# A change to a kernel

A Trainium2 kernel in Tile for eight cores. Each change is traced through the code before it is run; then its result is given, and at the end why.

## The inputs

From the reference program:

~~~python
D_MODEL = 1024
BATCH = 1
SEQ = 512
DEPTH = 1
N_HEADS_ATTN = 8
HEAD_DIM = 64
V_DIM = 2 * HEAD_DIM
QK_WIDTH = N_HEADS_ATTN * 2 * HEAD_DIM
ATTN_WIDTH = N_HEADS_ATTN * V_DIM
Q_BLOCK = 128
N_BUCKETS = 32
MAX_DISTANCE = 128
CONV_WIDTH = D_MODEL
CONV_K = 3
IN_SPLITS = (QK_WIDTH, 2 * QK_WIDTH, 2 * QK_WIDTH + ATTN_WIDTH,
             2 * QK_WIDTH + ATTN_WIDTH + CONV_WIDTH,
             2 * QK_WIDTH + ATTN_WIDTH + 2 * CONV_WIDTH,
             2 * QK_WIDTH + ATTN_WIDTH + 3 * CONV_WIDTH,
             2 * QK_WIDTH + ATTN_WIDTH + 3 * CONV_WIDTH + D_MODEL)
IN_COLS = 2 * QK_WIDTH + ATTN_WIDTH + 3 * CONV_WIDTH + 2 * D_MODEL
N_GROUPS = 4
EXPERTS_PER_GROUP = 8
N_EXPERTS = N_GROUPS * EXPERTS_PER_GROUP
TOP_K_IN_GROUP = 2
D_EXPERT = 512
EXPERT_BLOCK = 128
LN_EPS = 1e-5
DN_ALPHA = (2 * DEPTH) ** 0.25
DN_BETA = (8 * DEPTH) ** -0.25
kernel_name = "hybrid_diffattn_shortconv_hmoe_deepnorm"
_drawn_inputs = setup_float32
def setup_float32(seed: int = 0) -> dict:
    key = jax.random.key(0)
    ks = jax.random.split(key, 24)
    def nrm(k, shape, scale):
        return jax.random.normal(k, shape, jnp.float32) * scale
    L, D = DEPTH, D_MODEL
    return {
        "x": nrm(ks[0], (BATCH, SEQ, D), 1.0),
        "ln0_g": 1.0 + nrm(ks[1], (D,), 0.02),
        "ln0_b": nrm(ks[2], (D,), 0.02),
        "rel_table": nrm(ks[3], (N_BUCKETS, N_HEADS_ATTN), 0.5),
        "w_in": nrm(ks[4], (L, D, IN_COLS), D ** -0.5),
        "gate_b": nrm(ks[5], (L, 2, D), 0.1),
        "lam_vecs": nrm(ks[6], (L, 4, HEAD_DIM), 0.1),
        "subln_g": 1.0 + nrm(ks[7], (L, V_DIM), 0.02),
        "w_attn_proj": nrm(ks[8], (L, ATTN_WIDTH, D), ATTN_WIDTH ** -0.5),
        "conv_w": nrm(ks[9], (L, CONV_K, CONV_WIDTH), CONV_K ** -0.5),
        "w_conv_proj": nrm(ks[10], (L, CONV_WIDTH, D), CONV_WIDTH ** -0.5),
        "w_out": nrm(ks[11], (L, D, D), D ** -0.5 * DN_BETA),
        "ln1_g": 1.0 + nrm(ks[12], (L, D), 0.02),
        "ln1_b": nrm(ks[13], (L, D), 0.02),
        "w_rg": nrm(ks[14], (L, D, N_GROUPS), D ** -0.5),
        "b_rg": nrm(ks[15], (L, N_GROUPS), 0.01),
        "w_re": nrm(ks[16], (L, D, N_EXPERTS), D ** -0.5),
        "b_re": nrm(ks[17], (L, N_EXPERTS), 0.01),
        "w1": nrm(ks[18], (L, N_EXPERTS, D, D_EXPERT), D ** -0.5),
        "w3": nrm(ks[19], (L, N_EXPERTS, D, D_EXPERT), D ** -0.5),
        "w2": nrm(ks[20], (L, N_EXPERTS, D_EXPERT, D), D_EXPERT ** -0.5 * DN_BETA),
        "ln2_g": 1.0 + nrm(ks[21], (L, D), 0.02),
        "ln2_b": nrm(ks[22], (L, D), 0.02),
    }
def setup_float32(seed=0):
    import zlib
    import numpy as np
    out = dict(_drawn_inputs(seed))
    spreads = {}
    factors = {'gate_b': 3.258,
     'subln_g': 8.0,
     'b_rg': 192.974,
     'b_re': 21.298,
     'ln2_g': 20.432,
     'ln2_b': 21.196}
    for name, (base, spread) in spreads.items():
        noise = np.random.default_rng([zlib.crc32(name.encode()), seed]).standard_normal(out[name].shape)
        drawn = base * np.exp(spread * noise) if base else spread * noise
        out[name] = __import__('jax').numpy.asarray(drawn.astype(out[name].dtype))
    for name, factor in factors.items():
        out[name] = (out[name] * factor).astype(out[name].dtype)
    return out
def setup_inputs():
    return {k: jnp.asarray(v).astype(jnp.bfloat16) for k, v in setup_float32(0).items()}
~~~

## The kernel

This version passes the check below. Parts that the changes do not touch are left out, as marked.

~~~python
import numpy as np
import ml_dtypes
import concourse.bass as bass
from concourse import mybir
BF = mybir.dt.bfloat16
F32 = mybir.dt.float32
ALU = mybir.AluOpType
AF = mybir.ActivationFunctionType
AX = mybir.AxisListType
ALPHA = 2.0 ** 0.25
# ... lines 11 to 17 stand in the diff
        rel = 511 - u
        if rel < 0:
            oh[32, u] = 1.0
            continue
        if rel < 16:
            b = rel
        else:
            v = np.float32(np.log(np.float32(rel) / np.float32(16))) / np.float32(np.log(8.0)) * np.float32(16)
            b = min(16 + int(v), 31)
        oh[b, u] = 1.0
    return oh
def _constants():
    cb = np.zeros((128, 512), np.float32)
    cb[:, 0:128] = np.eye(128)
    cb[:, 128:256] = np.eye(128)[::-1]
    cb[:, 256:384] = np.triu(np.ones((128, 128)), 1)
    cb[:, 384:512] = 1.0
    cf = np.zeros((128, 128 + 128 + 16), np.float32)
    cf[:, 0:128] = np.eye(128)
    i = np.arange(128)
    cf[:, 128:256] = 0.5 * ((i[:, None] % 64) == (i[None, :] % 64))
    cf[:, 256:272] = np.tile(np.arange(4) * 128.0 + 1.0, 4)[None, :]
    return cb.astype(ml_dtypes.bfloat16), cf
def kernel(tc, ins, outs):
    nc = tc.nc
    x = ins["x"]
    w_in = ins["w_in"]
    out = outs[0]
    pid = nc.sync.partition_id()
    cb_np, cf_np = _constants()
    cb_d = nc.inline_tensor(cb_np, name="k_cb")
    cf_d = nc.inline_tensor(cf_np, name="k_cf")
    oh_d = nc.inline_tensor(_bucket_onehot().astype(ml_dtypes.bfloat16), name="k_oh")
    vs = np.zeros((12, 6, 128), np.float32)
    for k in range(6):
        vs[2 * k, k, 0:64] = 1.0
        vs[2 * k + 1, k, 64:128] = 1.0
    vs_d = nc.inline_tensor(vs.astype(ml_dtypes.bfloat16), name="k_vs")
# ... lines 56 to 63 stand in the diff
        def bulk_dma(out, in_, depth=2):
            d = nc.sync.dma_start(out=out, in_=in_)
            if len(bulk) >= depth:
# ... lines 67 to 103 stand in the diff
        pairm = cf[:, 128:256]
        gofs = cf[:, 256:272]
        iota1t = sp.tile([128, 512], F32, name="iota1t")
        iota1 = iota1t[:]
        vrows = sp.tile([12, 512], BF, name="vrows")
        for k, ap in enumerate([ins["ln0_g"][:], ins["ln0_b"][:], ins["ln1_g"][0, :], ins["ln1_b"][0, :], ins["ln2_g"][0, :], ins["ln2_b"][0, :]]):
            nc.gpsimd.dma_start(out=vrows[2 * k:2 * k + 2, :], in_=ap.rearrange("(h c) -> h c", h=2))
        vsel = sp.tile([12, 6, 128], BF, name="vsel")
# ... lines 112 to 118 stand in the diff
        brow = sp.tile([1, 36], BF, name="brow")
        nc.gpsimd.dma_start(out=brow[:, 0:4], in_=ins["b_rg"][0:1, :])
        nc.gpsimd.dma_start(out=brow[:, 4:36], in_=ins["b_re"][0:1, :])
        def big(nm, key, tag):
            t = wp.tile([128, 8, 1024], BF, name=nm, tag=tag)
            for k in range(2):
                bulk_dma(t[:, 4 * k:4 * k + 4, :], ins[key][0, k * 512:(k + 1) * 512, :].rearrange("(c p) n -> p c n", p=128))
            return t
        wcp = big("wcp", "w_conv_proj", "wcp")
        wap = big("wap", "w_attn_proj", "wap")
        wot = big("wot", "w_out", "wot")
        w13 = []
        w2s = []
        for e in range(4):
            a = wp.tile([128, 2, 8, 512], BF, name=f"w13_{e}", tag=("w13a", "w13b", "wap", "win")[e])
            if e % 2 == 0:
                w2t = wp.tile([128, 2, 4, 1024], BF, name=f"w2_{e}", tag=("w2a", "wcp")[e // 2])
            b = w2t[:, e % 2, :, :]
            bulk_dma(a[:, 0, :, :], ins["w1"][0, bass.ds(pid + e * 8, 1), :, :].rearrange("e (c p) n -> p (e c) n", p=128))
            bulk_dma(a[:, 1, :, :], ins["w3"][0, bass.ds(pid + e * 8, 1), :, :].rearrange("e (c p) n -> p (e c) n", p=128))
            bulk_dma(b, ins["w2"][0, bass.ds(pid + e * 8, 1), :, :].rearrange("e (c p) n -> p (e c) n", p=128))
            w13.append(a)
            w2s.append(b)
        def vec_ps(k):
# ... lines 143 to 163 stand in the diff
        nc.vector.tensor_scalar(out=hgb[:], in0=par[:, 33:35], scalar1=0.5, scalar2=None, op0=ALU.mult)
        cw = par[:, 35:38]
        vps = mm_ps()
        vps2 = mm_ps()
        nc.tensor.matmul(vps[0:1, :], lhsT=tab[:, :], rhs=oh[:, 0:512], start=True, stop=True)
        nc.tensor.matmul(vps2[0:1, 0:128], lhsT=tab[:, :], rhs=oh[:, 512:640], start=True, stop=True)
        vec = sp.tile([1, 640], BF, name="vec")
        nc.vector.tensor_copy(vec[:, 0:512], vps[0:1, :])
        nc.vector.tensor_copy(vec[:, 512:640], vps2[0:1, 0:128])
        nc.scalar.dma_start(out=vec_d[:, :], in_=vec[:])
        hank = sp.tile([128, 512], BF, name="hank")
        nc.scalar.dma_start(out=hank[:], in_=bass.AP(vec_d, 0, [[1, 128], [1, 512]]))
        lp = sp.tile([128, 2, 64], F32, name="lp")
        lv = lamv[:].rearrange("p (a b) d -> p a b d", b=2)
        nc.vector.tensor_tensor(out=lp[:], in0=lv[:, :, 0, :], in1=lv[:, :, 1, :], op=ALU.mult)
        ls = sp.tile([128, 2], F32, name="ls")
        nc.vector.tensor_reduce(out=ls[:], in_=lp[:], axis=AX.X, op=ALU.add)
        le = sp.tile([128, 2], F32, name="le")
        nc.scalar.activation(out=le[:], in_=ls[:], func=AF.Exp)
# ... lines 183 to 237 stand in the diff
                nc.vector.tensor_reduce(out=nm[:], in_=sps[:, :n], axis=AX.X, op=ALU.max, negate=True)
                e = rp.tile([128, 512], BF, name=f"e{hh}", bufs=2)
                l = rp.tile([128, 1], F32, name=f"l{hh}")
# ... lines 241 to 299 stand in the diff
        def ln_stats(src, name):
            st = rp.tile([128, 6], F32, name=name + "st")
            nc.vector.bn_stats(out=st[:], in_=src)
            mv = rp.tile([128, 3], F32, name=name + "mv")
            nc.vector.bn_aggr(out=mv[:, 0:2], in_=st[:])
            nc.vector.tensor_tensor(out=mv[:, 2:3], in0=mv[:, 0:1], in1=mv[:, 0:1], op=ALU.mult)
            ps = mm_ps()
            nc.tensor.matmul(ps[:, 0:3], lhsT=pairm, rhs=mv[:], start=True, stop=True)
            mm = rp.tile([128, 3], F32, name=name + "mm")
            nc.vector.tensor_copy(mm[:], ps[:, 0:3])
            t = rp.tile([128, 1], F32, name=name + "t")
            nc.vector.scalar_tensor_tensor(out=t[:], in0=mm[:, 0:1], scalar=mm[:, 0:1], in1=mm[:, 2:3], op0=ALU.mult, op1=ALU.subtract)
            nc.vector.tensor_tensor(out=t[:], in0=mm[:, 1:2], in1=t[:], op=ALU.subtract)
            rs = rp.tile([128, 1], F32, name=name + "rs")
            rsqrt(rs[:], t[:], EPS)
            return mm, rs
        mm0, rs0 = ln_stats(xo[:], "l0")
        res0 = sp.tile([128, 512], F32, name="res0")
        nc.vector.tensor_scalar(out=res0[:], in0=xo[:], scalar1=mm0[:, 0:1], scalar2=rs0[:], op0=ALU.subtract, op1=ALU.mult)
        nc.vector.tensor_tensor(out=res0[:], in0=res0[:], in1=vec_ps(0)[:], op=ALU.mult)
        nc.vector.tensor_tensor(out=res0[:], in0=res0[:], in1=vec_ps(1)[:], op=ALU.add)
        nc.gpsimd.tensor_scalar(out=res0[:], in0=res0[:], scalar1=ALPHA, scalar2=None, op0=ALU.mult)
        wrf = sp.tile([128, 8, 36], F32, name="wrf")
        nc.gpsimd.tensor_copy(wrf[:], wrb[:])
        b1f = rp.tile([128, 8, 64], F32, name="b1f", tag="th", bufs=2)
        nc.gpsimd.tensor_copy(b1f[:], b1c[:].unsqueeze(2).to_broadcast([128, 8, 64]))
        browf = sp.tile([1, 36], F32, name="browf")
        nc.vector.tensor_copy(browf[:], brow[:])
        onef = sp.tile([1, 64], F32, name="onef")
        nc.vector.memset(onef[:], 1.0)
        cps = mm_ps()
        for c in range(8):
            nc.tensor.matmul(cps[:64, 0:36], lhsT=b1f[:, c, :], rhs=wrf[:, c, :], start=(c == 0), stop=False)
        nc.tensor.matmul(cps[:64, 0:36], lhsT=onef[:], rhs=browf[:], start=False, stop=True)
        rconst = sp.tile([64, 36], F32, name="rconst")
        nc.vector.tensor_copy(rconst[:], cps[:64, 0:36])
        wrg = sp.tile([128, 8, 36], F32, name="wrg", tag="oh")
        nc.vector.tensor_tensor(out=wrg[:], in0=wrf[:], in1=g1c[:].unsqueeze(2).to_broadcast([128, 8, 36]), op=ALU.mult)
        pso = mm_ps()
        psy = mm_ps()
        for j in range(8):
            for r in range(8):
                nc.tensor.matmul(psy[:, j * 64:(j + 1) * 64], lhsT=wcp[:, r, j * 128:(j + 1) * 128], rhs=rcv1[:, r, 2, :], start=(r == 0), stop=(r == 7))
        for j in range(8):
            for r in range(8):
                nc.tensor.matmul(pso[:, j * 64:(j + 1) * 64], lhsT=wap[:, r, j * 128:(j + 1) * 128], rhs=rcv2[:, r, :], start=(r == 0), stop=(r == 7))
        ym = rp.tile([128, 8, 64], F32, name="ym", tag="th", bufs=2)
        nc.vector.tensor_tensor(out=ym[:], in0=psy[:].rearrange("p (j t) -> p j t", j=8), in1=rcv1[:, :, 1, :], op=ALU.mult)
        om = rp.tile([128, 8, 64], F32, name="om", tag="slu", bufs=2)
        nc.vector.tensor_tensor(out=om[:], in0=pso[:].rearrange("p (j t) -> p j t", j=8), in1=rcv1[:, :, 0, :], op=ALU.mult)
        mT = sp.tile([128, 8, 64], BF, name="mT")
        nc.vector.tensor_tensor(out=mT[:], in0=om[:], in1=ym[:], op=ALU.add)
        psm = mm_ps()
        for r in range(8):
            for h in range(2):
                nc.tensor.matmul(psm[h * 64:(h + 1) * 64, :], lhsT=mT[:, r, :], rhs=wot[:, r, h * 512:(h + 1) * 512], start=(r == 0), stop=(r == 7))
        tln = sp.tile([128, 512], F32, name="tln", tag="F1")
        nc.vector.tensor_tensor(out=tln[:], in0=psm[:], in1=res0[:], op=ALU.add)
        mm1, rs1 = ln_stats(tln[:], "l1")
        n1b = sp.tile([128, 512], BF, name="n1b")
        nc.vector.tensor_scalar(out=n1b[:], in0=tln[:], scalar1=mm1[:, 0:1], scalar2=rs1[:], op0=ALU.subtract, op1=ALU.mult)
        n1f = sp.tile([128, 512], F32, name="n1f", tag="F3")
        nc.vector.tensor_scalar(out=n1f[:], in0=tln[:], scalar1=mm1[:, 0:1], scalar2=rs1[:], op0=ALU.subtract, op1=ALU.mult)
        H = sp.tile([128, 4, 1024], BF, name="H", tag="A8")
        Wl = sp.tile([128, 4, 4], F32, name="Wl")
        wsd = sp.tile([64, 8, 4], F32, name="wsd")
        tpf = mm_ps()
        for c in range(4):
            nc.tensor.transpose(tpf[:, c * 128:(c + 1) * 128], n1f[:, c * 128:(c + 1) * 128], identf)
        n1T = sp.tile([128, 4, 2, 64], F32, name="n1T", tag="F2")
        nc.scalar.copy(out=n1T[:], in_=tpf[:].rearrange("p (c h t) -> p c h t", c=4, h=2))
        lgp = mm_ps()
        for k in range(8):
            h, c = k // 4, k % 4
            nc.tensor.matmul(lgp[:64, 0:36], lhsT=n1T[:, c, h, :], rhs=wrg[:, k, :], start=(k == 0), stop=(k == 7))
        lg = sp.tile([64, 36], F32, name="lg")
        nc.vector.tensor_tensor(out=lg[:], in0=lgp[:64, 0:36], in1=rconst[:], op=ALU.add)
        ngm = sp.tile([64, 1], F32, name="ngm")
        nc.vector.tensor_reduce(out=ngm[:], in_=lg[:, 0:4], axis=AX.X, op=ALU.max, negate=True)
        eg = sp.tile([64, 4], F32, name="eg")
        gsum = sp.tile([64, 1], F32, name="gsum")
        nc.scalar.activation(out=eg[:], in_=lg[:, 0:4], func=AF.Exp, bias=ngm[:], accum_out=gsum[:])
        pen = sp.tile([64, 4], F32, name="pen")
        nc.vector.tensor_scalar(out=pen[:], in0=lg[:, 0:4], scalar1=ngm[:], scalar2=0.0, op0=ALU.add, op1=ALU.is_lt)
        em = sp.tile([64, 4, 8], F32, name="em")
        nc.vector.scalar_tensor_tensor(out=em[:], in0=pen[:].unsqueeze(2).to_broadcast([64, 4, 8]), scalar=-1e30, in1=lg[:, 4:36].rearrange("p (g s) -> p g s", g=4), op0=ALU.mult, op1=ALU.add)
# ... lines 386 to 390 left out
        nc.scalar.activation(out=ee[:], in_=em[:], func=AF.Exp, bias=nm1[:])
# ... lines 392 to 398 left out
        with tc.collective(replica_groups=GROUPS, shared_outs=[H[:], Wl[:]], sems=2) as cc:
            s1, s2 = cc.sems
            i1 = 0
            for h in range(2):
                i1 += cc.remote_dma_broadcast_einops(H[:, :, h * 512:(h + 1) * 512], n1b[h * 64:(h + 1) * 64, :], remote_sem=s1, repeat="R (a b) c -> S (R a) b c", sizes={"a": 16, "b": 4})
            i2 = cc.remote_dma_broadcast_einops(Wl[:], wsd[:], remote_sem=s2, rearrange="R (a b) S c -> S (R a) b c", sizes={"a": 16, "b": 4})
            cc.wait_inc(s2, i2, acquire=[Wl[:]])
            cc.wait_inc(s1, i1, acquire=[H[:]])
# ... lines 407 to 409 left out
        pos = mm_ps()
# ... lines 411 to 415 left out
        nc.vector.tensor_tensor(out=sl[:], in0=pos[:, 0:16], in1=gofs, op=ALU.add)
        nc.vector.tensor_tensor(out=sl[:], in0=sl[:], in1=I2, op=ALU.mult)
        slot = sp.tile([128, 4], F32, name="slot")
        nc.vector.tensor_reduce(out=slot[:], in_=sl[:].rearrange("p (b g) -> p b g", g=4), axis=AX.X, op=ALU.add)
        wsum = sp.tile([128, 4], F32, name="wsum")
        nc.vector.tensor_reduce(out=wsum[:], in_=Wl[:], axis=AX.X, op=ALU.add)
        wsb = sp.tile([128, 4], BF, name="wsb")
        nc.vector.tensor_copy(wsb[:], wsum[:])
        P = sp.tile([128, 4, 512], BF, name="P", tag="P4")
        for b in range(4):
            nc.vector.tensor_scalar(out=P[:, b, :], in0=iota1, scalar1=slot[:, b:b + 1], scalar2=None, op0=ALU.is_equal)
        XT = sp.tile([128, 8, 512], BF, name="XT", tag="B8")
        for c in range(8):
            ps = mm_ps()
            for b in range(4):
                nc.tensor.matmul(ps[:], lhsT=H[:, b, c * 128:(c + 1) * 128], rhs=P[:, b, :], start=(b == 0), stop=(b == 3))
            if c % 2 == 0:
                nc.scalar.activation(out=XT[:, c, :], in_=ps[:], func=AF.Identity, scale=g1c[:, c:c + 1], bias=b1c[:, c:c + 1])
            else:
                nc.vector.tensor_scalar(out=XT[:, c, :], in0=ps[:], scalar1=g1c[:, c:c + 1], scalar2=b1c[:, c:c + 1], op0=ALU.mult, op1=ALU.add)
        gps = mm_ps()
# ... lines 437 to 441 left out
        GT = sp.tile([128, 4, 512], BF, name="GT", tag="G4")
        for e in range(4):
            tp = tp_ps([128, 512])
            for b in range(4):
                nc.tensor.transpose(tp[:, b * 128:(b + 1) * 128], P[:, b, e * 128:(e + 1) * 128], ident)
            nc.vector.tensor_copy(GT[:, e, :], tp[:])
        res1 = sp.tile([128, 512], F32, name="res1")
        nc.vector.tensor_tensor(out=res1[:], in0=n1f[:], in1=vec_ps(2)[:], op=ALU.mult)
        nc.vector.tensor_tensor(out=res1[:], in0=res1[:], in1=vec_ps(3)[:], op=ALU.add)
        nc.gpsimd.tensor_scalar(out=res1[:], in0=res1[:], scalar1=ALPHA, scalar2=None, op0=ALU.mult)
        Y = sp.tile([128, 4, 1024], BF, name="Y", tag="C8")
        for e in range(4):
            p1 = mm_ps()
            p3 = mm_ps()
# ... lines 456 to 461 left out
            th = rp.tile([128, 512], F32, name="th", tag="th", bufs=2)
            nc.scalar.activation(out=th[:], in_=p1[:], func=AF.Tanh, scale=0.5)
            sl_ = rp.tile([128, 512], F32, name="slu", tag="slu", bufs=2)
            nc.vector.scalar_tensor_tensor(out=sl_[:], in0=th[:], scalar=1.0, in1=p1[:], op0=ALU.add, op1=ALU.mult)
            hid = rp.tile([128, 512], BF, name="hid", bufs=2)
            nc.vector.scalar_tensor_tensor(out=hid[:], in0=sl_[:], scalar=0.5, in1=p3[:], op0=ALU.mult, op1=ALU.mult)
            for h in range(2):
                py = mm_ps()
# ... lines 470 to 475 left out
        snd3 = sp.tile([128, 2, 4, 512], BF, name="snd3", tag="A8")
        rcv3 = sp.tile([128, 8, 512], BF, name="rcv3", tag="B8")
        for h in range(2):
            for b in range(4):
                ps = mm_ps()
                for e in range(4):
                    nc.tensor.matmul(ps[:], lhsT=GT[:, e, b * 128:(b + 1) * 128], rhs=Y[:, e, h * 512:(h + 1) * 512], start=(e == 0), stop=(e == 3))
                if b % 2 == 0:
                    nc.scalar.copy(out=snd3[:, h, b, :], in_=ps[:])
                else:
                    nc.vector.tensor_copy(snd3[:, h, b, :], ps[:])
        with tc.collective(replica_groups=GROUPS, shared_outs=[rcv3[:]], sems=1) as cc:
            (s1,) = cc.sems
            i1 = 0
            for h in range(2):
                i1 += cc.remote_dma_broadcast_einops(rcv3[h * 64:(h + 1) * 64, :, :], snd3[:, h, :, :], remote_sem=s1, rearrange="R (S a) b c -> S (a b) R c", sizes={"a": 16, "b": 4})
            cc.wait_inc(s1, i1, acquire=[rcv3[:]])
        psf = mm_ps()
        for r in range(8):
            nc.tensor.matmul(psf[:], lhsT=ident, rhs=rcv3[:, r, :], start=(r == 0), stop=(r == 7))
        t2n = sp.tile([128, 512], F32, name="t2n", tag="F4")
        nc.vector.tensor_tensor(out=t2n[:], in0=psf[:], in1=res1[:], op=ALU.add)
        mm2, rs2 = ln_stats(t2n[:], "l2")
        nc.vector.tensor_scalar(out=t2n[:], in0=t2n[:], scalar1=mm2[:, 0:1], scalar2=rs2[:], op0=ALU.subtract, op1=ALU.mult)
        nc.vector.tensor_tensor(out=t2n[:], in0=t2n[:], in1=vec_ps(4)[:], op=ALU.mult)
        fo = sp.tile([128, 512], BF, name="fo")
        nc.vector.tensor_tensor(out=fo[:], in0=t2n[:], in1=vec_ps(5)[:], op=ALU.add)
        fin = sp.tile([128, 8, 512], BF, name="fin", tag="A8")
        with tc.collective(replica_groups=GROUPS, shared_outs=[fin[:]], sems=1) as cc:
            (s1,) = cc.sems
            i1 = cc.remote_dma_broadcast_einops(fin[:], fo[:], remote_sem=s1, repeat="R p c -> S p R c")
            cc.wait_inc(s1, i1, acquire=[fin[:]])
# ... lines 508 to 510 left out
~~~

## The check

Each version is built for the chip and then run in the instruction-level simulator with its race detector on. The run must end, and the outputs must be finite and agree with the reference within bounds. A version can fail by a data race, a semaphore race, a deadlock, NaN or inf, wrong values, a read of memory that it has not written, or a refusal by the build. The simulator fills memory that was never written with NaN and refuses most reads of bytes that still belong to an earlier tile. Tile gives a tile its slot at its first write; tiles of one tag take their slots in the order in which the code first writes them, while other ready work may be reordered; a deadlock over slots is found when the kernel is built.

## Change 1, to the kernel above

~~~diff
--- before.py
+++ after.py
@@ -11,7 +11,7 @@
 EPS = 1e-5
 GROUPS = [list(range(8))]
 def input_shard_spec():
-    return {"rel_table": (None, ("core_a", "core_b", "hbm"))}
+    return {"rel_table": (None, ("core_a", "core_b", "hbm")), "x": (None, ("core_a", "core_b", "hbm"), None)}
 def _bucket_onehot():
     oh = np.zeros((33, 640), np.float32)
     for u in range(640):
@@ -56,8 +56,18 @@
     vec_d = nc.dram_tensor("k_vec", [1, 640], BF)
     with tc.sbuf_pool(name="w", bufs=1) as wp, tc.sbuf_pool(name="s", bufs=1) as sp, \
             tc.sbuf_pool(name="r", bufs=3) as rp, tc.psum_pool(name="ps", bufs=1) as pp:
-        def mm_ps(name="mm", bufs=6, shape=(128, 512), dt=F32):
-            return pp.tile(list(shape), dt, name=name, tag="mm", bufs=bufs)
+        PTAGS = [("S", 3), ("pj", 2), ("S", 3), ("pj", 2), ("S", 3), ("o", 1)]
+        pctr = [0]
+        def ps_tag(tag, bufs, shape=(128, 512), dt=F32):
+            return pp.tile(list(shape), dt, name="p" + tag, tag=tag, bufs=bufs)
+        def mm_ps():
+            tag, n = PTAGS[pctr[0] % 6]
+            pctr[0] += 1
+            return ps_tag(tag, n)
+        def s_ps():
+            return ps_tag("S", 3)
+        def pj_ps():
+            return ps_tag("pj", 2)
         def tp_ps(shape, dt=BF):
             return pp.tile(list(shape), dt, name="tp", tag="tp", bufs=2)
         bulk = []
@@ -67,37 +77,80 @@
                 tc.add_manual_dep(d.ins, bulk[-depth].ins.name, mybir.DependencyInfo(mybir.DependencyClass.Sync, mybir.DependencyReason.DATA), reason="bulk throttle")
             bulk.append(d)
             return d
-        xall = sp.tile([128, 4, 1024], BF, name="xall", tag="B8")
-        xt = [xall[:, t, :] for t in range(4)]
-        nall = sp.tile([128, 4, 1024], BF, name="nall", tag="C8")
-        for t in range(4):
-            nc.sync.dma_start(out=xt[t], in_=x[0, t * 128:(t + 1) * 128, :])
-        tab = sp.tile([33, 1], BF, name="tab")
-        nc.vector.memset(tab[32:33, :], -1e30)
-        nc.scalar.dma_start(out=tab[0:32, :], in_=ins["rel_table"][:, :])
-        oh = sp.tile([33, 640], BF, name="oh", tag="oh")
-        nc.scalar.dma_start(out=oh[:], in_=oh_d[:, :])
+        mhalf = sp.tile([128, 1], F32, name="mhalf")
+        nc.gpsimd.memset(mhalf[:], -0.5)
+        x64 = sp.tile([64, 1024], BF, name="x64", tag="B8")
+        nc.sync.dma_start(out=x64[:], in_=x[0, :, :])
+        rowsA = sp.tile([16, 128], BF, name="rowsA")
+        for k, nm in enumerate(["ln0_g", "ln0_b"]):
+            nc.scalar.dma_start(out=rowsA[k * 8:(k + 1) * 8, :], in_=ins[nm][:].rearrange("(c p) -> c p", p=128))
         cb = sp.tile([128, 512], BF, name="cb")
         nc.scalar.dma_start(out=cb[:], in_=cb_d[:, :])
         ident = cb[:, 0:128]
         jrev = cb[:, 128:256]
         tri = cb[:, 256:384]
         ones = cb[:, 384:512]
+        tab = sp.tile([33, 1], BF, name="tab")
+        nc.vector.memset(tab[32:33, :], -1e30)
+        nc.scalar.dma_start(out=tab[0:32, :], in_=ins["rel_table"][:, :])
+        oh = sp.tile([33, 640], BF, name="oh", tag="oh")
+        nc.scalar.dma_start(out=oh[:], in_=oh_d[:, :])
         rows = sp.tile([64, 128], BF, name="rows")
-        nc.gpsimd.memset(rows[:], 0.0)
-        for k, nm in enumerate(["ln0_g", "ln0_b"]):
-            nc.scalar.dma_start(out=rows[k * 8:(k + 1) * 8, :], in_=ins[nm][:].rearrange("(c p) -> c p", p=128))
+        nc.vector.memset(rows[:], 0.0)
+        warm = sp.tile([128, 1], F32, name="warm")
+        nc.scalar.activation(out=warm[:], in_=mhalf[:], func=AF.Exp)
+        win = wp.tile([128, 8, 8, 128], BF, name="win", tag="win")
+        def win_dma(sidx, depth=3):
+            return bulk_dma(win[:, sidx, :, :],
+                            w_in[0, :, bass.ds(pid * 128 + sidx * 1024, 128)].rearrange("(c p) n -> p c n", p=128), depth=depth)
+        for sidx in (1, 0, 2):
+            win_dma(sidx)
+        def rsqrt(dst, var, eps, scale=1.0):
+            n = var.shape[0]
+            tmp = rp.tile([128, 1], F32, name="rs_tmp")
+            nc.vector.tensor_scalar(out=tmp[:n], in0=var, scalar1=scale, scalar2=eps, op0=ALU.mult, op1=ALU.add)
+            nc.gpsimd.tensor_tensor(out=dst, in0=tmp[:n], in1=mhalf[:n], op=ALU.pow)
+        st0 = sp.tile([64, 2, 6], F32, name="st0")
+        for h in range(2):
+            nc.vector.bn_stats(out=st0[:, h, :], in_=x64[:, h * 512:(h + 1) * 512])
+        mv0 = sp.tile([64, 2], F32, name="mv0")
+        nc.vector.bn_aggr(out=mv0[:], in_=st0[:])
+        rs00 = sp.tile([64, 1], F32, name="rs00")
+        rsqrt(rs00[:], mv0[:, 1:2], EPS)
+        parA = sp.tile([128, 16], F32, name="parA")
+        prowA = tp_ps([128, 16])
+        nc.tensor.transpose(prowA[:], rowsA[:], ident[:16, :16])
+        nc.scalar.copy(out=parA[:], in_=prowA[:])
+        n64 = sp.tile([64, 1024], BF, name="n64", tag="C8")
+        hown = sp.tile([128, 8, 64], BF, name="hown")
+        hT = sp.tile([128, 8, 8, 64], BF, name="hT", tag="A8")
+        with tc.collective(replica_groups=GROUPS, shared_outs=[hT[:]], sems=1) as cc:
+            (s1,) = cc.sems
+            i1 = 0
+            for h in range(2):
+                nc.vector.tensor_scalar(out=n64[:, h * 512:(h + 1) * 512], in0=x64[:, h * 512:(h + 1) * 512], scalar1=mv0[:, 0:1], scalar2=rs00[:], op0=ALU.subtract, op1=ALU.mult)
+                tpn = tp_ps([128, 4, 64])
+                for k in range(4):
+                    nc.tensor.transpose(tpn[:, k, :], n64[:, (h * 4 + k) * 128:(h * 4 + k + 1) * 128], ident[:64, :64])
+                for k in range(4):
+                    c = h * 4 + k
+                    if k % 2 == 0:
+                        nc.scalar.activation(out=hown[:, c, :], in_=tpn[:, k, :], func=AF.Identity, scale=parA[:, c:c + 1], bias=parA[:, 8 + c:9 + c])
+                    else:
+                        lastev = nc.vector.tensor_scalar(out=hown[:, c, :], in0=tpn[:, k, :], scalar1=parA[:, c:c + 1], scalar2=parA[:, 8 + c:9 + c], op0=ALU.mult, op1=ALU.add)
+                i1 += cc.remote_dma_broadcast_einops(hT[:, :, h * 4:(h + 1) * 4, :], hown[:, h * 4:(h + 1) * 4, :], remote_sem=s1, repeat="R p c t -> S p R c t")
+            cc.wait_inc(s1, i1, acquire=[hT[:]])
+        nc.sync.dma_start(out=rows[33:35, :], in_=ins["gate_b"][0, :, bass.ds(pid * 128, 128)])
+        nc.sync.dma_start(out=rows[35:38, :], in_=ins["conv_w"][0, :, bass.ds(pid * 128, 128)])
+        for i, sidx in enumerate((4, 5, 3, 6, 7)):
+            d = win_dma(sidx)
+            if i == 0:
+                tc.add_manual_dep(d.ins, lastev.ins.name, mybir.DependencyInfo(mybir.DependencyClass.Sync, mybir.DependencyReason.DATA), reason="bulk after gather")
         for k, nm in enumerate(["ln1_g", "ln1_b"]):
             nc.gpsimd.dma_start(out=rows[16 + k * 8:24 + k * 8, :], in_=ins[nm][0, :].rearrange("(c p) -> c p", p=128))
         nc.gpsimd.dma_start(out=rows[32:33, :], in_=ins["subln_g"][0:1, :])
-        nc.sync.dma_start(out=rows[33:35, :], in_=ins["gate_b"][0, :, bass.ds(pid * 128, 128)])
-        nc.sync.dma_start(out=rows[35:38, :], in_=ins["conv_w"][0, :, bass.ds(pid * 128, 128)])
         lamv = sp.tile([128, 4, 64], BF, name="lamv")
         nc.gpsimd.dma_start(out=lamv[:], in_=ins["lam_vecs"][0, :, :].partition_broadcast(128))
-        win = wp.tile([128, 8, 8, 128], BF, name="win", tag="win")
-        for sidx in (0, 1, 2, 4, 5, 3, 6, 7):
-            bulk_dma(win[:, sidx, :, :],
-                     w_in[0, :, bass.ds(pid * 128 + sidx * 1024, 128)].rearrange("(c p) n -> p c n", p=128), depth=3)
         cf = sp.tile([128, 272], F32, name="cf")
         nc.gpsimd.dma_start(out=cf[:], in_=cf_d[:, :])
         identf = cf[:, 0:128]
@@ -112,7 +165,7 @@
         nc.gpsimd.dma_start(out=vsel[:], in_=vs_d[:, :, :])
         xo = sp.tile([128, 512], BF, name="xo")
         for h in range(2):
-            nc.sync.dma_start(out=xo[h * 64:(h + 1) * 64, :], in_=x[0, bass.ds(pid * 64, 64), h * 512:(h + 1) * 512])
+            nc.sync.dma_start(out=xo[h * 64:(h + 1) * 64, :], in_=x[0, :, h * 512:(h + 1) * 512])
         wrb = sp.tile([128, 8, 36], BF, name="wrb")
         nc.gpsimd.dma_start(out=wrb[:, :, 0:4], in_=ins["w_rg"][0, :, :].rearrange("(c p) n -> p c n", p=128))
         nc.gpsimd.dma_start(out=wrb[:, :, 4:36], in_=ins["w_re"][0, :, :].rearrange("(c p) n -> p c n", p=128))
@@ -143,21 +196,12 @@
             ps = mm_ps()
             nc.tensor.matmul(ps[:], lhsT=vsel[:, k, :], rhs=vrows[:], start=True, stop=True)
             return ps
-        mhalf = sp.tile([128, 1], F32, name="mhalf")
-        nc.gpsimd.memset(mhalf[:], -0.5)
         nc.gpsimd.iota(iota1, pattern=[[1, 512]], base=1, channel_multiplier=0, allow_small_or_imprecise_dtypes=True)
-        warm = sp.tile([128, 1], F32, name="warm")
-        nc.scalar.activation(out=warm[:], in_=mhalf[:], func=AF.Exp)
-        def rsqrt(dst, var, eps, scale=1.0):
-            n = var.shape[0]
-            tmp = rp.tile([128, 1], F32, name="rs_tmp")
-            nc.vector.tensor_scalar(out=tmp[:n], in0=var, scalar1=scale, scalar2=eps, op0=ALU.mult, op1=ALU.add)
-            nc.gpsimd.tensor_tensor(out=dst, in0=tmp[:n], in1=mhalf[:n], op=ALU.pow)
         prow = tp_ps([128, 64])
         nc.tensor.transpose(prow[:], rows[:], ident[:64, :64])
         par = sp.tile([128, 64], F32, name="par")
         nc.vector.tensor_copy(par[:], prow[:])
-        g0c, b0c, g1c, b1c = (par[:, k * 8:(k + 1) * 8] for k in range(4))
+        g1c, b1c = (par[:, k * 8:(k + 1) * 8] for k in range(2, 4))
         sg8 = sp.tile([128, 1], F32, name="sg8")
         nc.vector.tensor_scalar(out=sg8[:], in0=par[:, 32:33], scalar1=0.8, scalar2=None, op0=ALU.mult)
         hgb = sp.tile([128, 2], F32, name="hgb")
@@ -183,55 +227,24 @@
         nlam = sp.tile([128, 1], F32, name="nlam")
         nc.vector.tensor_tensor(out=nlam[:], in0=le[:, 1:2], in1=le[:, 0:1], op=ALU.subtract)
         nc.vector.tensor_scalar(out=nlam[:], in0=nlam[:], scalar1=-0.2, scalar2=None, op0=ALU.add)
-        hT = sp.tile([128, 8, 512], BF, name="hT", tag="A8")
-        nts = []
-        for t in range(4):
-            st = rp.tile([128, 2, 6], F32, name="st")
-            for h in range(2):
-                nc.vector.bn_stats(out=st[:, h, :], in_=xt[t][:, h * 512:(h + 1) * 512])
-            mv = rp.tile([128, 2], F32, name="mv")
-            nc.vector.bn_aggr(out=mv[:], in_=st[:])
-            rs = rp.tile([128, 1], F32, name="rs")
-            rsqrt(rs[:], mv[:, 1:2], EPS)
-            nt = nall[:, t, :]
-            nc.vector.tensor_scalar(out=nt, in0=xt[t], scalar1=mv[:, 0:1], scalar2=rs[:], op0=ALU.subtract, op1=ALU.mult)
-            nts.append(nt)
-        for c2 in range(4):
-            tp = tp_ps([128, 2, 512])
-            for k in range(2):
-                for t in range(4):
-                    c = c2 * 2 + k
-                    nc.tensor.transpose(tp[:, k, t * 128:(t + 1) * 128], nts[t][:, c * 128:(c + 1) * 128], ident)
-            for k in range(2):
-                c = c2 * 2 + k
-                if k == 0:
-                    nc.scalar.activation(out=hT[:, c, :], in_=tp[:, k, :], func=AF.Identity, scale=g0c[:, c:c + 1], bias=b0c[:, c:c + 1])
-                else:
-                    nc.vector.tensor_scalar(out=hT[:, c, :], in0=tp[:, k, :], scalar1=g0c[:, c:c + 1], scalar2=b0c[:, c:c + 1], op0=ALU.mult, op1=ALU.add)
         def proj(sidx):
-            ps = mm_ps()
+            ps = pj_ps()
             for c in range(8):
-                nc.tensor.matmul(ps[:], lhsT=win[:, sidx, c, :], rhs=hT[:, c, :], start=(c == 0), stop=(c == 7))
+                nc.tensor.matmul(ps[:], lhsT=win[:, sidx, c, :], rhs=hT[:, :, c, :], start=(c == 0), stop=(c == 7))
             return ps
+        snd1 = sp.tile([128, 8, 3, 64], BF, name="snd1", tag="G4")
+        snd2 = sp.tile([128, 8, 64], BF, name="snd2")
+        rcv1 = sp.tile([128, 8, 3, 64], BF, name="rcv1", tag="P4")
+        rcv2 = sp.tile([128, 8, 64], BF, name="rcv2")
         qT = sp.tile([128, 512], BF, name="qT")
         kT = sp.tile([128, 512], BF, name="kT")
-        psq = proj(0)
-        nc.scalar.activation(out=qT[:], in_=psq[:], func=AF.Identity, scale=0.125)
-        psk = proj(1)
-        nc.vector.tensor_copy(kT[:], psk[:])
-        psv = mm_ps()
-        for t in range(4):
-            for c in range(8):
-                nc.tensor.matmul(psv[:, t * 128:(t + 1) * 128], lhsT=hT[:, c, t * 128:(t + 1) * 128], rhs=win[:, 2, c, :], start=(c == 0), stop=(c == 7))
         v = sp.tile([128, 4, 128], BF, name="v")
-        nc.scalar.copy(out=v[:], in_=psv[:].rearrange("p (t n) -> p t n", t=4))
-        snd1 = sp.tile([128, 8, 3, 64], BF, name="snd1", tag="G4")
-        snd2 = sp.tile([128, 8, 64], BF, name="snd2")
-        for i in range(4):
+        A = {}
+        def at_scores(i):
             n = (i + 1) * 128
             es, lsum = [], []
             for hh in range(2):
-                sps = mm_ps()
+                sps = s_ps()
                 nc.tensor.matmul(sps[:, :n], lhsT=jrev, rhs=hank[:, (3 - i) * 128:512], start=True, stop=False)
                 nc.tensor.matmul(sps[:, :n], lhsT=qT[hh * 64:(hh + 1) * 64, i * 128:(i + 1) * 128], rhs=kT[hh * 64:(hh + 1) * 64, :n], start=False, stop=True)
                 nm = rp.tile([128, 1], F32, name=f"nm{hh}")
@@ -241,59 +254,96 @@
                 nc.scalar.activation(out=e[:, :n], in_=sps[:, :n], func=AF.Exp, bias=nm[:], accum_out=l[:])
                 es.append(e)
                 lsum.append(l)
+            A[i] = (es, lsum)
+        def at_mix(i):
+            n = (i + 1) * 128
+            es, lsum = A[i]
             r2 = rp.tile([128, 1], F32, name="r2")
             nc.vector.reciprocal(r2[:], lsum[1][:])
             co = rp.tile([128, 1], F32, name="co")
             nc.vector.scalar_tensor_tensor(out=co[:], in0=lsum[0][:], scalar=nlam[:], in1=r2[:], op0=ALU.mult, op1=ALU.mult)
             a = rp.tile([128, 512], BF, name="a", bufs=2)
             nc.vector.scalar_tensor_tensor(out=a[:, :n], in0=es[1][:, :n], scalar=co[:], in1=es[0][:, :n], op0=ALU.mult, op1=ALU.add)
+            l2e = rp.tile([128, 1], F32, name="l2e")
+            nc.vector.tensor_scalar(out=l2e[:], in0=lsum[0][:], scalar1=lsum[0][:], scalar2=EPS, op0=ALU.mult, op1=ALU.mult)
             tp = tp_ps([128, 512])
             for j in range(i + 1):
                 nc.tensor.transpose(tp[:, j * 128:(j + 1) * 128], a[:, j * 128:(j + 1) * 128], ident)
             aT = rp.tile([128, 512], BF, name="aT", bufs=2)
-            nc.vector.tensor_copy(aT[:, :n], tp[:, :n])
-            ops = mm_ps()
+            nc.scalar.copy(out=aT[:, :n], in_=tp[:, :n])
+            A[i] = (aT, l2e)
+        def at_av(i):
+            aT, l2e = A[i]
+            ops = ps_tag("o", 1)
             for j in range(i + 1):
                 nc.tensor.matmul(ops[:, :128], lhsT=aT[:, j * 128:(j + 1) * 128], rhs=v[:, j, :], start=(j == 0), stop=(j == i))
             sq = rp.tile([128, 128], F32, name="sq")
             ss = rp.tile([128, 1], F32, name="ss")
             nc.scalar.activation(out=sq[:], in_=ops[:, :128], func=AF.Square, accum_out=ss[:])
-            l2e = rp.tile([128, 1], F32, name="l2e")
-            nc.vector.tensor_scalar(out=l2e[:], in0=lsum[0][:], scalar1=lsum[0][:], scalar2=EPS, op0=ALU.mult, op1=ALU.mult)
             ms = rp.tile([128, 1], F32, name="ms")
             nc.vector.scalar_tensor_tensor(out=ms[:], in0=ss[:], scalar=1.0 / 128, in1=l2e[:], op0=ALU.mult, op1=ALU.add)
             rr = rp.tile([128, 1], F32, name="rr")
             nc.gpsimd.tensor_tensor(out=rr[:], in0=ms[:], in1=mhalf[:], op=ALU.pow)
             on = rp.tile([128, 128], BF, name="on")
-            nc.vector.tensor_scalar(out=on[:], in0=ops[:, :128], scalar1=rr[:], scalar2=None, op0=ALU.mult)
+            nc.scalar.activation(out=on[:], in_=ops[:, :128], func=AF.Copy, scale=rr[:])
+            A[i] = on
+        def at_out(i):
             tpo = tp_ps([128, 128])
-            nc.tensor.transpose(tpo[:], on[:], ident)
+            nc.tensor.transpose(tpo[:], A[i][:], ident)
             nc.vector.tensor_scalar(out=snd2[:, 2 * i:2 * i + 2, :], in0=tpo[:].rearrange("p (s t) -> p s t", s=2), scalar1=sg8[:], scalar2=None, op0=ALU.mult)
+        psk = proj(1)
+        nc.vector.tensor_copy(kT[:], psk[:])
+        psq = proj(0)
+        nc.scalar.activation(out=qT[:], in_=psq[:], func=AF.Identity, scale=0.125)
+        psv = pj_ps()
+        for t in range(2):
+            for c in range(8):
+                nc.tensor.matmul(psv[:, t * 128:(t + 1) * 128], lhsT=hT[:, 2 * t:2 * t + 2, c, :], rhs=win[:, 2, c, :], start=(c == 0), stop=(c == 7))
+        at_scores(3)
+        for t in range(2, 4):
+            for c in range(8):
+                nc.tensor.matmul(psv[:, t * 128:(t + 1) * 128], lhsT=hT[:, 2 * t:2 * t + 2, c, :], rhs=win[:, 2, c, :], start=(c == 0), stop=(c == 7))
+        nc.scalar.copy(out=v[:], in_=psv[:].rearrange("p (t n) -> p t n", t=4))
         pscc = proj(4)
         ccs = sp.tile([128, 512], F32, name="ccs", tag="F1")
         nc.scalar.copy(out=ccs[:], in_=pscc[:])
+        at_scores(2)
+        at_mix(3)
         pscx = proj(5)
         u = sp.tile([128, 514], F32, name="u", tag="F4")
         nc.gpsimd.memset(u[:, 0:2], 0.0)
         nc.vector.tensor_tensor(out=u[:, 2:514], in0=ccs[:], in1=pscx[:], op=ALU.mult)
+        at_av(3)
+        at_scores(1)
+        at_mix(2)
+        pscb = proj(3)
         t1 = sp.tile([128, 512], F32, name="t1", tag="F2")
         nc.gpsimd.tensor_scalar(out=t1[:], in0=u[:, 2:514], scalar1=cw[:, 2:3], scalar2=None, op0=ALU.mult)
+        at_out(3)
+        at_av(2)
+        at_scores(0)
+        at_mix(1)
         t2 = sp.tile([128, 512], F32, name="t2", tag="F3")
         nc.vector.scalar_tensor_tensor(out=t2[:], in0=u[:, 1:513], scalar=cw[:, 1:2], in1=t1[:], op0=ALU.mult, op1=ALU.add)
         t3 = sp.tile([128, 512], F32, name="t3", tag="F1")
         nc.vector.scalar_tensor_tensor(out=t3[:], in0=u[:, 0:512], scalar=cw[:, 0:1], in1=t2[:], op0=ALU.mult, op1=ALU.add)
-        pscb = proj(3)
         nc.vector.tensor_tensor(out=snd1[:, :, 2, :], in0=t3[:].rearrange("p (s t) -> p s t", s=8), in1=pscb[:].rearrange("p (s t) -> p s t", s=8), op=ALU.mult)
-        for k in range(2):
+        def gate(k):
             psg = proj(6 + k)
             th = rp.tile([128, 512], F32, name="th", tag="th", bufs=2)
             nc.scalar.activation(out=th[:], in_=psg[:], func=AF.Tanh, scale=0.5, bias=hgb[:, k:k + 1])
             nc.vector.tensor_scalar(out=snd1[:, :, k, :], in0=th[:].rearrange("p (s t) -> p s t", s=8), scalar1=0.5, scalar2=0.5, op0=ALU.mult, op1=ALU.add)
-        rcv1 = sp.tile([128, 8, 3, 64], BF, name="rcv1", tag="P4")
-        rcv2 = sp.tile([128, 8, 64], BF, name="rcv2")
+        psg0 = gate(0)
+        at_out(2)
+        at_av(1)
+        at_mix(0)
+        gate(1)
+        at_out(1)
         with tc.collective(replica_groups=GROUPS, shared_outs=[rcv1[:], rcv2[:]], sems=2) as cc:
             s1, s2 = cc.sems
+            at_av(0)
             i1 = cc.remote_dma_broadcast_einops(rcv1[:].rearrange("p r k t -> p r (k t)"), snd1[:].rearrange("p r k t -> p r (k t)"), remote_sem=s1, rearrange="R p S c -> S p R c")
+            at_out(0)
             i2 = cc.remote_dma_broadcast_einops(rcv2[:], snd2[:], remote_sem=s2, rearrange="R p S c -> S p R c")
             cc.wait_inc(s1, i1, acquire=[rcv1[:]])
             cc.wait_inc(s2, i2, acquire=[rcv2[:]])
~~~

### Trace

1. Hunks in order.
 - `input_shard_spec` shards `x` on its token axis.
 - `mm_ps` becomes a cycle over PSUM tags `S`(3), `pj`(2), `o`(1), beside `tp`(2).
 - The load and LN0 of all 512 tokens become a 64-token `x64`/`n64` and a gather into `hT` [128,8,8,64], tag `A8`. New names are `rowsA`, `parA`, `hown`, `st0`, `mv0`, `rs00`; `mhalf`, `warm`, `rsqrt`, `win` move up. One manual edge to `lastev` is added.
 - `xo` reads the shard; `par` no longer gives `g0c`, `b0c`.
 - Projections index `hT[:, :, c, :]`. Attention is split into `at_scores`, `at_mix`, `at_av`, `at_out`, interleaved with projections; two stages sit inside the second collective.

2. Sharding. 512 tokens over 8 cores give `x` as [1,64,1024]. `x[0, :, :]` fills `x64` [64,1024], and `x[0, :, h*512:(h+1)*512]` fills 64 rows of `xo`. Does shard order equal `pid`? `rel_table` uses the same axes, and its single column is the head paired with `w_in` columns `pid * 128`. So shard number and `pid` agree, and `xo` holds tokens 64·pid onward as before.

3. LN0. `bn_stats` takes halves 0:512 and 512:1024 of 64 rows, and `bn_aggr` merges them over 1024 features. `rsqrt(rs00[:], mv0[:, 1:2], EPS)` has n = 64, with `tmp[:64]` and `mhalf[:64]`. `nc.gpsimd.memset(mhalf[:], -0.5)` stands before every use of `mhalf`, and GpSimd's `pow` operands are all in SBUF.

4. Parameters. `rowsA` rows 0–7 are gain and 8–15 bias, each a 128-wide chunk. The transpose of [16,128] with `ident[:16, :16]` gives [128,16], so `parA[:, c]` is gain chunk c and `parA[:, 8+c]` bias chunk c. At c = 7 the bias slice is 15:16, the last column. `cb`, which holds `ident`, is loaded before it. The old `rows[0:16]` now hold zeros from `nc.vector.memset(rows[:], 0.0)`, so the transpose into `prow` reads no unwritten bytes. `par` columns 16–31 come from `range(2, 4)`, which yields exactly two slices; no printed line still names `g0c`.

5. Gather. At h = 0, `tpn` [128,4,64] receives four transposes of [64,128]; k = 0 and 2 leave by ScalarE, k = 1 and 3 by VectorE. Both read one bank: is that a collision? The Trainium skill's PSUM page makes concurrent reads of one bank and quadrant an error, but Tile serializes two engines on one bank of a tensor. Each transpose writes 64 two-byte elements starting at 128-byte multiples, so every pair is an aligned word.
 `hown[:, 0:4, :]` is then sent to `hT[:, :, 0:4, :]`; h = 1 does chunks 4–7. The string `R p c t -> S p R c t` is `fin`'s `R p c -> S p R c` with one more axis, so sender R lands at index R. `hT[p, R, c, t]` therefore holds token 64R + t, feature 128c + p. `i1` sums both broadcasts, and the wait acquires all of `hT` before the first projection.

6. Manual edge. The DMA for `win` section 4 waits on `lastev`, the VectorE write for c = 7. Can it form a cycle on the sync queue? `lastev` needs `x64`, `rowsA`, `cb` and the transposes; `x64` is the only sync load among these and is issued earlier. `bulk` holds sections 1, 0, 2, so section 4 also waits on section 1, which waits on nothing. No cycle arises.

7. Projection operands. `hT[:, :, c, :]` is [128,8,64], partition dim first, 512 moving columns in order R·64 + t, into one bank of 512 fp32. For V, `hT[:, 2*t:2*t+2, c, :]` gives 128 stationary columns; t = 3 takes R = 6, 7, tokens 384–511. Both are element steps along the partition, which the SBUF page allows. Whether the builder accepts an [8,64] moving shape beside a [512] output, the Trainium skill does not say; element counts agree, and that remains a small risk.

8. PSUM space: 3 + 2 + 1 + 2 = 8 banks, each tile within 2 KiB. `psv` stays open across `at_scores(3)`, but its four accumulation groups run whole and one after another. Clearing bits for t = 2 leaves the data of t = 0 and 1, and the scores use other banks.

9. Slots, walking code order. `pj`: `psk`, `psq`, then `psv` after `kT` frees `psk`; `pscc` after `qT`; `pscx` after `v`; `pscb` after `ccs`; gate 0 after `u`; gate 1 after the `snd1` product. Every freeing reader precedes the next tile.
 - `S`: `at_scores` takes two, each freed by its own Exp.
 - `e0`/`e1` have 2 buffers: i = 3 and 2 fill them; `at_mix(3)` precedes `at_scores(1)`, and `at_mix(2)` precedes `at_scores(0)`.
 - `l0`/`l1` have 3 buffers; the fourth comes after `at_mix(3)` has used the first, `l2e` included.
 - `aT` has 2: `at_av(3)` comes before `at_mix(2)`, `at_av(2)` before `at_mix(1)`, `at_av(1)` before `at_mix(0)`.
 - `o` has 1: `sq` and `on` of i finish inside the same `at_av`.
 - `tp` alternates with each user's copy directly behind it.
 Is there a wait upon something later in the code? None is found, so the slot graph follows code order.

10. The cycling `mm_ps` afterwards. Printed calls run `vps` S, `vps2` pj, stats S, `vec_ps` pj and S, `cps` o, `pso` S, `psy` pj, `psm` S. `o` would block only where a tile stays open over six further calls. In the expert loop `p1` and `p3` close before `py`, judging by printed lines; lines 456–461 and 470–475 are left out.

11. Attention values. `A[i]` goes from (es, lsum) to (aT, l2e) to `on`, each read in its own stage order: for i = 0, scores, mix, av, out. `nlam`, `hank`, `sg8`, `hgb` are written before. `on` becomes ScalarE `AF.Copy` with `scale=rr[:]`, a [128,1] pointer, which ACTIVATE takes; it reads PSUM, writes SBUF, and equals the old product. `psg0 = gate(0)` binds None and is unused.

12. Second collective. `at_av(0)` reads `aT`, `l2e`, `v` and `mhalf`; the `snd1` broadcast follows both gates. `at_out(0)` writes `snd2[:, 0:2, :]` before the `snd2` broadcast, and `at_out(1..3)` wrote columns 2–7, so all eight entries are filled.

13. Slot reuse and space. `hT` is the first tenant of `A8` and `H` the next, ordered after the last projection; `B8` and `C8` shrink their first tenants. `t3` takes `F1` after `ccs` was read for `u`. Growth is mainly `hown` at 1 KiB and a few small tiles, so no sum is needed.

14. Weighing. No fault appears. The riskiest new access is the projections' read of the remotely written `hT`, closed by `cc.wait_inc(s1, i1, acquire=[hT[:]])` together with `i1 +=` for both halves. Residual doubt lies in the builder's view of three-dimensional matmul operands and of compute inside the collective block. The forecast is a pass.

Verdict before the run: it passes the check (chance of passing: 82 in 100).

### Result

The version was refused by the build.

~~~text
AssertionError: matmul: the stationary operand (lhsT) lowers to [[4096, 128], [512, 2], [1, 64]], which must be a [K, M] pattern with exactly one free dimension (got 3 dims including the partition dim); slice or rearrange lhsT so its free dims merge (the compiler back end: "RHS AP can only have one free dimension")
~~~

## Trying a fix

The message rejects the V projection's `lhsT=hT[:, 2 * t:2 * t + 2, c, :]`. With `hT` now [128, 8, 8, 64], a partition holds 8·8·64 = 4096 elements, neighbouring sender indices R lie 8·64 = 512 apart, and tokens lie 1 apart: [[4096, 128], [512, 2], [1, 64]]. The two 64-token runs are not adjacent, so they do not merge into 128 columns. The change's sender-major layout and this slice set it off; both V loops carry it. `proj` passes its two free dimensions as rhs, which the message does not restrict. Each V matmul needs one 64-column run as lhsT. Splitting each token block into two partition halves of `psv` supplies it and leaves the gather alone; `psm` is filled by halves the same way. The other printed stationary slices have one free dimension.

~~~diff
--- before.py
+++ after.py
@@ -298,10 +298,12 @@
         psv = pj_ps()
         for t in range(2):
-            for c in range(8):
-                nc.tensor.matmul(psv[:, t * 128:(t + 1) * 128], lhsT=hT[:, 2 * t:2 * t + 2, c, :], rhs=win[:, 2, c, :], start=(c == 0), stop=(c == 7))
+            for s in range(2):
+                for c in range(8):
+                    nc.tensor.matmul(psv[s * 64:(s + 1) * 64, t * 128:(t + 1) * 128], lhsT=hT[:, 2 * t + s, c, :], rhs=win[:, 2, c, :], start=(c == 0), stop=(c == 7))
         at_scores(3)
         for t in range(2, 4):
-            for c in range(8):
-                nc.tensor.matmul(psv[:, t * 128:(t + 1) * 128], lhsT=hT[:, 2 * t:2 * t + 2, c, :], rhs=win[:, 2, c, :], start=(c == 0), stop=(c == 7))
+            for s in range(2):
+                for c in range(8):
+                    nc.tensor.matmul(psv[s * 64:(s + 1) * 64, t * 128:(t + 1) * 128], lhsT=hT[:, 2 * t + s, c, :], rhs=win[:, 2, c, :], start=(c == 0), stop=(c == 7))
         nc.scalar.copy(out=v[:], in_=psv[:].rearrange("p (t n) -> p t n", t=4))
         pscc = proj(4)
~~~

Each lhsT becomes [[4096, 128], [1, 64]], and token 128t + 64s + j still lands on partition 64s + j of `psv`. The eight groups run whole, one after another, and a start flag clears bits without touching finished data. No tile, slot or byte is added. What remains is a second fault hidden behind this one: `AF.Copy` with a pointer scale, or compute inside the collectives. A pass is likely. Chance of passing: 82 in 100.

The patched version passed the check.

The pass confirms that one-run stationary slices cure the refusal for the check; the patched version was not run on a chip. The gather and the interleaving stay. The patch gives up the full-width V product: each 128-token block now takes two sets of eight matmuls with 64 stationary columns. Another place to mend is the layout of `hT`, with chunks before ranks. Both V hunks ran together, so neither is proven alone.

## Why change 1 failed

The deciding rule comes from the message, whose ground is the compiler back end: outside DoubleRow, a matmul's stationary operand may have one free dimension only, once its free dims have merged. Two free dims such as these, of counts 2 and 64, merge only where the outer step equals the inner step times the inner count, here 1·64 = 64 elements; the slice's outer step was 512. Before the change `hT` was [128, 8, 512] and `lhsT=hT[:, c, t * 128:(t + 1) * 128]` was one contiguous run of 128 elements, so the single V loop of that version kept the rule.

On a chip. The build refuses this version, so no program exists and nothing reaches a chip.

The trace in hindsight. Step 7 met the line, noted that the slice "gives 128 stationary columns", and closed with "Both are element steps along the partition, which the SBUF page allows." The steps do stay inside the partition, and that rule of partitions was kept; the build's rule on how many free dims `lhsT` may have is a further one, and step 7 took the first as enough to accept the slice. The step counted elements and never wrote the slice as steps, although every stationary slice of `hT`, `H` and `n1T` printed before the change has one free dimension.

It also put its doubt on the moving operand, "an [8,64] moving shape beside a [512] output". The patched version keeps that operand and passes, so the doubt was misplaced. Step 14 named three-dimensional matmul operands only in general, as residual doubt; its "No fault appears" and its forecast of a pass were false. The words "RHS AP" in the assertion are the back end's own, quoted as the ground for the lhsT rule. The printed code could raise the suspicion but not prove the refusal.

To carry over. When a change alters a tile's layout or the slice that a matmul takes from it, write each matmul's `lhsT` slice as step and count pairs and check that its free dims merge into one; an equal element count is not enough.
